# A change to a kernel

A Trainium2 kernel in raw Bass. Each change is traced through the code before it is run; then its result is given, and at the end why.

## The inputs

From the reference program:

~~~python
D_MODEL = 1024
BATCH = 1
SEQ = 512
DEPTH = 2
N_META = 16
N_EVEN = (DEPTH + 1) // 2
N_ODD = DEPTH // 2
S5_WIDTH = D_MODEL // 2
S5_GROUP = 16
S5_GROUPS = S5_WIDTH // S5_GROUP
S5_STATE = 64
S5_DT_MIN = 0.001
S5_DT_MAX = 0.1
SB_HEAD_DIM = 64
SB_WIDTH = D_MODEL // 2
SB_HEADS = SB_WIDTH // SB_HEAD_DIM
SB_BLOCK = 128
HG_WIDTH = D_MODEL
HG_DK = 128
HG_HEADS = HG_WIDTH // HG_DK
HG_DV = HG_WIDTH // HG_HEADS
HG_CHUNK = 64
D_FF = 4 * D_MODEL
IN_AB = S5_WIDTH + 3 * SB_WIDTH
IN_C = 4 * HG_WIDTH
ALPHA = (2.0 * DEPTH) ** 0.25
BETA = (8.0 * DEPTH) ** -0.25
LN_EPS = 1e-5
RMS_EPS = 1e-6
kernel_name = 'hybrid_s5_stickbreak_hgrn2_deepnorm_meta'
~~~

The reference program's inputs, by name, type and shape:

~~~text
x: float32 [1, 512, 1024]
meta: float32 [16, 1024]
w_in_ab: float32 [1, 1024, 2048]
s5_lam_re: float32 [1, 32, 64]
s5_lam_im: float32 [1, 32, 64]
s5_log_dt: float32 [1, 32]
s5_b_re: float32 [1, 32, 64, 16]
s5_b_im: float32 [1, 32, 64, 16]
s5_c_re: float32 [1, 32, 16, 64]
s5_c_im: float32 [1, 32, 16, 64]
s5_d: float32 [1, 32, 16]
s5_w_glu: float32 [1, 512, 512]
s5_b_glu: float32 [1, 512]
w_out_ab: float32 [1, 1024, 1024]
w_in_c: float32 [1, 1024, 4096]
hgrn_gamma: float32 [2, 1024]
hgrn_norm_g: float32 [1, 1024]
w_out_c: float32 [1, 1024, 1024]
ln_mix_g: float32 [2, 1024]
ln_mix_b: float32 [2, 1024]
mlp_w_up: float32 [2, 1024, 4096]
mlp_b_up: float32 [2, 4096]
mlp_w_down: float32 [2, 4096, 1024]
mlp_b_down: float32 [2, 1024]
ln_mlp_g: float32 [2, 1024]
ln_mlp_b: float32 [2, 1024]
~~~

## The kernel

This version passes the check below. Parts that the changes do not touch are left out, as marked.

~~~python
from contextlib import ExitStack
import concourse.bass as bass
from concourse import mybir
ALU = mybir.AluOpType
ACT = mybir.ActivationFunctionType
F32 = mybir.dt.float32
F32R = mybir.dt.float32r
I32 = mybir.dt.int32
P = 128
D = 1024
KC = D // P
SEQ, NMETA = 512, 16
L = SEQ + NMETA
LH = L // 2
LPAD = 640
LEAD = 112
# ... lines 17 to 20 left out
CH = 4
NCH = L // CH
NBLK = 5
NPAIR = 4
# ... lines 25 to 30 left out
STAGES = {}
# ... lines 32 to 34 left out
    for name, slots, tiles in [
        ("uqk", 6, 12), ("v", 2, 2 * NBLK), ("glu", 1, 4), ("out_ab", 4, 8),
        ("up00", 8, 16), ("down00", 8, 8), ("up01", 8, 16), ("down01", 8, 8),
        *layer1, ("g", 4, 8), ("out_c", 4, 8),
        ("up10", 8, 16), ("down10", 8, 8), ("up11", 8, 16), ("down11", 8, 8),
    ]:
# ... lines 41 to 52 left out
    for name, (_, _, _, tiles) in STAGES.items():
# ... lines 54 to 59 left out
FREE = 1
NROWS = 13
BIG = 1.0e30
UNIT_A = 432
UNIT = (UNIT_A, 400, 512)
NUNIT = 6 * NPAIR
class Chain:
    def __init__(self, eng, sem):
        self.eng, self.sem, self.count = eng, sem, 0
    def step(self, ins):
        ins.then_inc(self.sem, 1)
        self.count += 1
    def settle(self):
        self.eng.wait_ge(self.sem, self.count)
def trunk(nc, x, meta, w_in_ab, s5_lam_re, s5_lam_im, s5_log_dt, s5_b_re, s5_b_im, s5_c_re, s5_c_im,
          s5_d, s5_w_glu, s5_b_glu, w_out_ab, w_in_c, hgrn_gamma, hgrn_norm_g, w_out_c,
          ln_mix_g, ln_mix_b, mlp_w_up, mlp_b_up, mlp_w_down, mlp_b_down, ln_mlp_g, ln_mlp_b, out):
    with ExitStack() as ctx:
        def sb(name, shape, dt=F32, where=ctx):
            return where.enter_context(nc.sbuf_tensor(name, shape, dt))
        def sem(name):
# ... lines 81 to 90 stand in the diff
        hh = sb("hh", [P, KC, LEAD + L], F32R)[:, :, LEAD:]
        hl = sb("hl", [P, KC, LEAD + L], F32R)[:, :, LEAD:]
# ... lines 93 to 97 left out
        tmp = sb("tmp", [P, 2, L])
        tmq = sb("tmq", [P, 2, L])
        total = sb("total", [P, L])
        ident = sb("ident", [P, P])
# ... lines 102 to 104 left out
        cols_b = sb("cols_b", [P, 112])
        lbp = sb("lbp", [P, 8, 8])
        m0 = ExitStack()
# ... lines 108 to 122 stand in the diff
        m0x = ExitStack()
        x_tok = sb("x_tok", [P, 4, D], F32, m0x)
        meta_tok = sb("meta_tok", [NMETA, D], F32, m0x)
        m0x.close()
        er = sb("er", [P, 16, NCH], F32, m0a)
        ei = sb("ei", [P, 16, NCH], F32, m0a)
# ... lines 129 to 131 left out
        ntri = sb("ntri", [P, P], F32, m0b)
        nones = sb("nones", [P, P], F32, m0b)
        hide = sb("hide", [P, UNIT_A], F32, m0b)
        hide0 = sb("hide0", [P, 4 * NMETA], F32, m0b)
        ident_r = sb("ident_r", [P, P], F32R, m0b)
        hide_r = sb("hide_r", [P, UNIT_A], F32R, m0b)
        hide0_r = sb("hide0_r", [P, 4 * NMETA], F32R, m0b)
        al = sb("al", [P, 2, 512], F32, m0b)
        sp = sb("sp", [P, 6, 512], F32, m0b)
        sp0 = sb("sp0", [P, 2, 4 * NMETA], F32, m0b)
        w0 = sb("w0", [P, 2, 4 * NMETA], F32, m0b)
# ... lines 143 to 148 left out
        def carve(src, at, shape):
            n = 1
            for k in shape:
                n *= k
# ... lines 153 to 160 stand in the diff
        m1k = ExitStack()
        kd = sb("kd", [P, 8, LEAD + L], F32, m1k)[:, :, LEAD:]
# ... lines 163 to 166 left out
        on = kd
# ... lines 168 to 175 left out
        same = sb("same", [P, P], F32, m1)
# ... lines 177 to 187 left out
        pb = ctx.enter_context(nc.psum_tensor("pb", [P, 8, 512], F32))
# ... lines 189 to 193 left out
        def halves(ap):
            return ap.rearrange("p (a c) -> p a c", a=2)
# ... lines 196 to 212 left out
        att_consts = sem("att_consts")
# ... lines 214 to 219 left out
        mix_hi = sem("mix_hi")
        mix_ready = sem("mix_ready")
# ... lines 222 to 239 left out
        par_dve = sem("par_dve")
        par_act = sem("par_act")
# ... lines 242 to 250 stand in the diff
        added = sem("added")
        rotated = sem("rotated")
        kern_done = sem("kern_done")
        kt_copied = sem("kt_copied")
        ss_ready = sem("ss_ready")
        y_done = sem("y_done")
        s5_y = sem("s5_y")
        ge_in = sem("ge_in")
        ge_gate = sem("ge_gate")
        ge_step = sem("ge_step")
        y_ready = sem("y_ready")
        gate_ready = sem("gate_ready")
        glu_out = sem("glu_out")
        z0_ready = sem("z0_ready")
        l0_ready = sem("l0_ready")
        sp0_ready = sem("sp0_ready")
        acc0_ready = sem("acc0_ready")
        w0_ready = sem("w0_ready")
        pv0_done = sem("pv0_done")
        mask_r = sem("mask_r")
# ... lines 271 to 277 left out
        o_hi = sem("o_hi")
# ... lines 279 to 303 left out
        def emptied(name, t):
            by, n = EMPTIED[STAGES[name][2] + t]
            return emptied_by[by], n
        def free_bank(name, t):
            by, n = EMPTIED[STAGES[name][2] + t - 2]
            return emptied_by[by], n
        def out_bank(t, half):
# ... lines 311 to 344 stand in the diff
                for name, (s0, slots, t0, tiles) in STAGES.items():
                    if s0 <= c < s0 + slots:
                        sp_.wait_ge(tile_done, t0 + tiles * (c - s0 + 1) // slots)
# ... lines 348 to 396 left out
        def _(pool):
# ... lines 398 to 406 left out
            def lows_ln(n):
# ... lines 408 to 424 left out
                if n < 3:
                    for m in range(KC):
                        pool.wait_ge(ln_out, 8 * n + m + 1)
                        pool.wait_ge(ln_hi, 8 * n + m + 1)
                        pool.tensor_tensor(flat(name, hl[:, m, :]), flat(name, h[:, m, :]),
                                           flat(name, hh[:, m, :].bitcast(F32)), ALU.subtract).then_inc(ready, 1)
            pool.memset(ident[:, :], 0.0).then_inc(consts, 1)
            pool.wait_ge(consts, 1)
            pool.affine_select(out=ident[:, :], in_=ident[:, :], compare_op=ALU.not_equal, fill=1.0,
# ... lines 434 to 436 left out
            low(0)
            low(1)
# ... lines 439 to 454 stand in the diff
            pool.memset(hide0[:, :], 0.0).then_inc(att_consts, 1)
            pool.wait_ge(att_consts, 4)
            pool.affine_select(out=ntri[:, :], in_=ntri[:, :], compare_op=ALU.is_ge, fill=0.0,
                               base=0, pattern=[[-1, P]], channel_multiplier=1).then_inc(att_consts, 1)
            for c0 in (16, 160):
                pool.affine_select(out=hide[:, c0:c0 + P], in_=hide[:, c0:c0 + P], compare_op=ALU.is_gt, fill=-BIG,
                                   base=0, pattern=[[1, P]], channel_multiplier=-1).then_inc(att_consts, 1)
            hide0_v = hide0[:, :].rearrange("p (a b) -> p a b", a=4)
            pool.affine_select(out=hide0_v, in_=hide0_v, compare_op=ALU.is_gt, fill=-BIG,
                               base=0, pattern=[[0, 4], [1, NMETA]], channel_multiplier=-1).then_inc(att_consts, 1)
            pool.affine_select(out=hide[:, 0:16], in_=hide[:, 0:16], compare_op=ALU.is_gt, fill=-BIG,
                               base=P - NMETA, pattern=[[1, NMETA]], channel_multiplier=-1).then_inc(att_consts, 1)
            pool.wait_ge(att_consts, 9)
            pool.affine_select(out=hide[:, 0:16], in_=hide[:, 0:16], compare_op=ALU.is_ge, fill=-BIG,
                               base=NMETA - P, pattern=[[0, NMETA]], channel_multiplier=1).then_inc(att_consts, 1)
            for i in range(NPAIR):
                y = uqk[:, i, :]
                pool.wait_ge(s5_y, 4 + FREE)
                pool.tensor_tensor(ga[:, :], y, y, ALU.mult).then_inc(ge_step, 1)
                pool.wait_ge(ge_step, i * 5 + 1)
                pool.tensor_scalar(ga[:, :], ga[:, :], 0.044715, 1.0, ALU.mult, ALU.add).then_inc(ge_step, 1)
                pool.wait_ge(ge_step, i * 5 + 2)
                pool.tensor_tensor(ga[:, :], ga[:, :], y, ALU.mult).then_inc(ge_step, 1)
                pool.wait_ge(ge_step, i * 5 + 3)
                pool.tensor_scalar(ga[:, :], ga[:, :], -GATE_MAX / 1.5957691216057308, None, ALU.max).then_inc(ge_in, 1)
# ... lines 480 to 488 stand in the diff
                lows(name)
# ... lines 490 to 496 left out
            def out_low(i):
                pool.wait_ge(mix_hi, 4 + i + 1)
# ... lines 499 to 511 left out
        def _(pe):
# ... lines 513 to 525 left out
            def run(name, rh, rl, ready_=None, order=None, cols_=256, kcs=KC, first=0, between=None):
                s0, slots, t0, tiles = STAGES[name]
# ... lines 528 to 543 left out
            def run_after(name, n):
                s0, _, t0, _ = STAGES[name]
# ... lines 546 to 561 left out
            def run_tok(name, starts, pieces=None):
                s0, slots, t0, _ = STAGES[name]
# ... lines 564 to 626 left out
            pe.transpose(pb[:, 5, 0:112], lin_b[:, :], ident[0:112, 0:112]).then_inc(rows_t, 1)
# ... lines 628 to 630 left out
            for ri in range(2):
                for q in range(4):
                    mm = pe.transpose(pb[:, 6 + ri, q * P:(q + 1) * P], cn[:, ri, q].rearrange("p d c -> p (d c)"),
                                      ident[:, :])
# ... lines 635 to 722 stand in the diff
                         [(0, 200, 128, 128), (200, 400, 128, 328)],
                         [(0, 256, 0, NMETA), (256, 512, 0, NMETA + 256)]][s]
                for first, (c0, c1, k0, q0) in enumerate(parts):
                    for hd, ps in enumerate(halves_of):
                        pe.matmul(pb[:, 2 * s + hd, c0:c1], uqk[ps, i + 8, k0:k0 + P], uqk[ps, i + 4, q0:q0 + c1 - c0],
                                  start=first == 0, stop=False, skip_group_check=True)
                c, mask = [(288, hide_r[:, 0:288]), (P, hide_r[:, 16:144]), (P - NMETA, hide_r[:, 32:144])][s]
                for hd in range(2):
                    pe.matmul(pb[:, 2 * s + hd, 0:c], ident_r[:, :], mask, start=False, stop=False,
                              skip_group_check=True).then_inc(z_ready, 1)
            def acc(g):
                i, n, s, hd, ps = head(g)
# ... lines 735 to 743 left out
                elif s == 1:
                    later(128, 256, sa[:, 160:288], False)
                    pe.wait_ge(later_ready, 4 * i + hd + 1)
                    mm = later(256, 400, lb[:, hd, :], True)
                else:
                    later(112, 240, sb_[:, 0:P], False)
                    pe.wait_ge(later_ready, 4 * i + hd + 3)
                    mm = later(240, 512, lc[:, hd, :], True)
                mm.then_inc(acc_ready, 1)
# ... lines 753 to 780 stand in the diff
            pv_pair(NUNIT // 2 - 1)
            run("glu", hh, hl, lambda n: (y_ready, n + 1), cols_=512, kcs=4)
            run("out_ab", hh, hl, lambda n: (o_evac, n + 2) if n < 4 else (mix_ready, n - 3),
# ... lines 784 to 787 left out
            def keys(i):
                pe.wait_ge(f_ke, 2 * i + 2)
                pe.wait_ge(*emptied(f"q{i // 2}", i % 2))
# ... lines 791 to 804 left out
            def chunk_sums(i):
                vc = slice(i * P, (i + 1) * P)
# ... lines 807 to 815 left out
            def head_output(i):
                vc = slice(i * P, (i + 1) * P)
# ... lines 818 to 895 left out
        def _(act):
# ... lines 897 to 903 left out
            def run(name, empty):
                s0, slots, t0, tiles = STAGES[name]
# ... lines 906 to 933 left out
            act.activation(pt[:, 0, :], cols_b[:, 96:112], ACT.Exp).then_inc(par_act, 1)
            act.wait_ge(par_dve, 2)
            act.activation(pt[:, 3, :], pt[:, 1, :], ACT.Exp).then_inc(par_act, 1)
            act.activation(lbp[:, 3, :], lbp[:, 1, :], ACT.Exp).then_inc(par_act, 1)
            act.activation(lbp[:, 4, :], lbp[:, 2, :], ACT.Exp).then_inc(par_act, 1)
            act.wait_ge(par_dve, 3)
            act.activation(pt[:, 6, :], pt[:, 5, :], ACT.Sin).then_inc(par_act, 1)
# ... lines 941 to 946 stand in the diff
                    j, k = divmod(t, NBLK)
                    n = rows(k)
# ... lines 949 to 989 stand in the diff
                me.step(act.activation(a, a, ACT.Exp, scale=-1.0))
                me.settle()
                return act.activation(a, a, ACT.Ln, bias=1.0)
            def pre(g):
# ... lines 994 to 998 left out
                softplus_part(al[:, g % 2, 0:c], pb[:, n, 0:c]).then_inc(l_ready, 1)
            def weigh(g):
# ... lines 1001 to 1004 left out
                    act.wait_ge(pv_done, g - 2 - g % 2)
# ... lines 1006 to 1012 stand in the diff
                me.settle()
# ... lines 1014 to 1032 stand in the diff
                if n == 4:
                    gelu_gate(i)
            weigh(NUNIT - 2)
            weigh(NUNIT - 1)
            outputs(NPAIR - 1)
# ... lines 1038 to 1045 left out
            s0, _, t0, per = STAGES["glu"]
            for m in range(per):
                e = tmp[:, (t0 + m) % 2, :]
                act.wait_ge(*emptied("glu", m))
                me.step(act.activation(e, e, ACT.Exp, scale=-1.0))
                me.settle()
                me.step(act.activation(e, e, ACT.Ln, bias=1.0))
                me.settle()
                act.activation(e, e, ACT.Exp, scale=-1.0).then_inc(gate_ready, 1)
# ... lines 1055 to 1061 stand in the diff
                me.settle()
                act.activation(o, o, ACT.Exp, scale=-0.5).then_inc(guessed, 1)
            def run_ln(n, bias=None):
                name = LN_STAGE[n]
                s0, slots, t0, tiles = STAGES[name]
# ... lines 1067 to 1096 left out
            def mlp(layer):
                for half in range(2):
                    c0 = 64 + 32 * layer + 16 * half
# ... lines 1100 to 1104 left out
            def f_gate(n):
# ... lines 1106 to 1113 left out
                act.activation(lf[:, :], e, ACT.Ln, bias=lbp[:, 5, n:n + 1],
                               scale=lbp[:, 6, n:n + 1]).then_inc(f_ln, 1)
# ... lines 1116 to 1202 left out
        def _(dve):
            me = Chain(dve, dve_self)
            TT, TS, STT = dve.tensor_tensor, dve.tensor_scalar, dve.scalar_tensor_tensor
# ... lines 1206 to 1230 left out
            def step(ins):
                me.step(ins)
                me.settle()
# ... lines 1234 to 1307 left out
            def powers_times(o, k1, srcr, srci, neg, done):
                t = carve(scratch, 0, [16, k1, 16])
                pr, pi = (pw[:, k, :, 0:k1].unsqueeze(3).broadcast_to([P, 16, k1, 16]) for k in range(2))
                xr, xi = (v.unsqueeze(2).broadcast_to([P, 16, k1, 16]) for v in (srcr, srci))
                step(TT(o[:, 0], pr, xr, ALU.mult))
                step(TT(t, pi, xi, ALU.mult))
                step(TT(o[:, 0], o[:, 0], t, ALU.subtract))
                step(TT(o[:, 1], pr, xi, ALU.mult))
                step(TT(t, pi, xr, ALU.mult))
                if neg:
                    line1 = o[:, 1].rearrange("p a b c -> p (a b c)")
                    STT(line1, line1, -1.0, t.rearrange("p a b c -> p (a b c)"), ALU.mult, ALU.subtract).then_inc(done, 1)
                else:
                    TT(o[:, 1], o[:, 1], t, ALU.add).then_inc(done, 1)
                dve.wait_ge(done, 1)
            for g, ps in enumerate(halves_of):
# ... lines 1324 to 1330 stand in the diff
            n = 1
            while n < NCH:
                m = min(n, NCH - n)
                wr, wi = (ew[:, k, :].unsqueeze(2).broadcast_to([P, 16, m]) for k in (0, 1))
# ... lines 1335 to 1342 left out
                if n < NCH:
# ... lines 1344 to 1346 left out
                    me.step(TT(ew[:, 0, :], ew[:, 2, :], ew[:, 3, :], ALU.subtract))
                    step(TS(ew[:, 1, :], ew[:, 4, :], 2.0, None, ALU.mult))
            dve.wait_ge(c_turned, 1)
            for ri in range(2):
                for g, ps in enumerate(halves_of):
# ... lines 1352 to 1392 stand in the diff
                    dve.wait_ge(y_done, q - 1)
                me.step(TT(va, eq, vb, ALU.mult))
                step(TT(vc, fq, vd, ALU.mult))
                step(TT(sr, va, vc, ALU.subtract))
                me.step(TT(va, eq, vd, ALU.mult))
                step(TT(vc, fq, vb, ALU.mult))
                TT(si, va, vc, ALU.add).then_inc(ss_ready, 1)
# ... lines 1400 to 1406 stand in the diff
                dve.wait_ge(l_ready, g + 1)
                if g >= 6:
                    dve.wait_ge(acc_ready, g - 3)
                STT(sp[:, n, 0:c], pb[:, n, 0:c], 0.0, al[:, g % 2, 0:c], ALU.max, ALU.add).then_inc(sp_ready, 1)
            def later_a(g, hd):
# ... lines 1412 to 1416 left out
            def later_b(g, i, hd):
                a, b, o = sp[:, hd, :], sp[:, 2 + hd, :], lc[:, hd, :]
                dve.wait_ge(sp_ready, g + 1)
                dve.wait_ge(later_ready, 4 * i + hd + 1)
                me.step(TT(o[:, 0:P], b[:, P:256], a[:, 160:288], ALU.add))
# ... lines 1422 to 1431 stand in the diff
                soft(g)
                if s == 0:
# ... lines 1434 to 1442 stand in the diff
            outputs_low(NPAIR - 1)
            t0 = STAGES["glu"][2]
            for m in range(5):
                if m < 4:
                    dve.wait_ge(tile_done, t0 + m + 1)
                    TS(halves(tmp[:, (t0 + m) % 2, :]), dense("glu", m), cols_b[:, 48 + m:49 + m], -GATE_MAX,
                       ALU.add, ALU.max).then_inc(emptied_by["dve"], 1)
# ... lines 1450 to 1461 stand in the diff
                    hm = flat(name, h[:, t, :])
                    wait_tile(name, t)
                    STT(hm, hm, ALPHA, flat(name, tmp[:, (t0 + t) % 2, :]), ALU.mult, ALU.add).then_inc(tmp_free, 1)
            def inv_sqrt(guess, x_, t, o, n):
# ... lines 1466 to 1469 left out
            def layer_norm(n, scale, bias=None):
                name = LN_STAGE[n]
                t0 = STAGES[name][2]
# ... lines 1473 to 1498 left out
                for t in range(4, KC - 1):
# ... lines 1500 to 1503 left out
                    ins = TT(tot, tot, hm(t), ALU.add)
# ... lines 1505 to 1528 left out
            def hidden(name):
                t0 = STAGES[name][2]
# ... lines 1531 to 1679 left out
~~~

## The check

Each version is built for the chip and then run in the instruction-level simulator with its race detector on. The run must end, and the outputs must be finite and agree with the reference within bounds. A version can fail by a data race, a semaphore race, a deadlock, NaN or inf, wrong values, a read of memory that it has not written, or a refusal by the build. The simulator fills memory that was never written with NaN and refuses most reads of bytes that still belong to an earlier tile.

## Change 1, to the kernel above

~~~diff
--- before.py
+++ after.py
@@ -81,10 +81,9 @@
             return ctx.enter_context(nc.semaphore(name))
         h = sb("h", [P, KC, L])
         mi = ExitStack()
-        btt = sb("btt", [P, 2, 4, P], F32, mi)
-        kt = sb("kt", [P, 2, 4, CH, 32], F32, mi)
-        bt = sb("bt", [P, 2, 4, CH, 32], F32, mi)
-        b0r = sb("b0r", [P, 2, 4, CH, 32], F32, mi)
+        btt = sb("btt", [P, 2, CH, P], F32, mi)
+        kt = sb("kt", [P, 2, CH, 32], F32, mi)
+        bt = sb("bt", [P, 2, 2, CH, 4, 32], F32, mi)
         cm = sb("cm", [P, 2, 2, 4, 5, 32], F32, mi)
         ss = sb("ss", [P, 2, 2, 4, NCH + 1], F32, mi)
         mi.close()
@@ -108,15 +107,15 @@
         uqk = sb("uqk", [P, 12, L], F32, m0)
         v0 = sb("v0", [P, NBLK, 512], F32, m0)
         m0a = ExitStack()
-        pw = sb("pw", [P, 2, 16, 5], F32, m0a)
-        bb = sb("bb", [P, 2, 16, 16], F32, m0a)
         cn = sb("cn", [P, 2, 4, 2, 64], F32, m0a)
-        co = sb("co", [P, 2, 16, 16], F32, m0a)
         lin_a = sb("lin_a", [P, P], F32, m0a)
         lin_b = sb("lin_b", [112, P], F32, m0a)
+        bb = sb("bb", [P, 2, 16, 16], F32, m0a)
+        co = sb("co", [P, 2, 16, 16], F32, m0a)
+        pw = sb("pw", [P, 2, 16, 5], F32, m0a)
         ldt = sb("ldt", [112, 2], F32, m0a)
         pt = sb("pt", [P, 26, 16], F32, m0a)
-        wb = sb("wb", [P, 2, 16, CH, 16], F32, m0a)
+        wb = sb("wb", [P, 2, CH, 16, 16], F32, m0a)
         wc = sb("wc", [P, 2, 16, 5, 16], F32, m0a)
         group = sb("group", [P, 2], F32, m0a)
         ew = sb("ew", [P, 5, 16], F32, m0a)
@@ -153,8 +152,6 @@
             names = [f"a{k}" for k in range(len(shape))]
             return src[:, at:at + n].rearrange(f"p ({' '.join(names)}) -> p {' '.join(names)}", **dict(zip(names, shape)))
         ga, ge = tmq[:, 0, :], tmq[:, 1, :]
-        uj = [w.rearrange("p (a c) -> p a c", a=4)
-              for w in (tmp[:, 0, :], tmp[:, 1, :], total[:, :])]
         rt = [tmq[:, par, :].rearrange("p (a c) -> p a c", a=4) for par in range(2)]
         m1 = ExitStack()
         v1 = sb("v1", [P, NBLK, D], F32, m1)
@@ -242,9 +239,8 @@
         c_turned = sem("c_turned")
         wb_ready = sem("wb_ready")
         wc_ready = sem("wc_ready")
-        zeroed = sem("zeroed")
         bt_ready = sem("bt_ready")
-        uj_ready = sem("uj_ready")
+        decays_ready = sem("decays_ready")
         cm_ready = sem("cm_ready")
         bt_turned = sem("bt_turned")
         btt_copied = sem("btt_copied")
@@ -311,34 +307,16 @@
             return (4, 5, 7, 6)[t] if half else t
         block = ctx.enter_context(nc.Block())
         halves_of = [slice(0, 64), slice(64, 128)]
-        def decays(eng, q):
-            eng.memset(rt[q % 2][:, :, 0:1], 0.0)
-            return eng.tensor_copy(rt[q % 2][:, :, 1:NCH],
-                                    pt[:, 18, 4 * q:4 * q + 4].unsqueeze(2).broadcast_to([P, 4, NCH - 1]))
-        def blocks(eng, o, x_, n):
-            return eng.tensor_tensor(o.rearrange("p a k (g c) -> p (a k) g c", g=2),
-                                      x_.rearrange("p a k c -> p (a k) c").unsqueeze(2).broadcast_to([P, n, 2, 16]),
-                                      group[:, :].unsqueeze(1).unsqueeze(3).broadcast_to([P, n, 2, 16]), ALU.mult)
-        def b_blocks(eng, q):
-            for ri in range(2):
-                ins = blocks(eng, bt[:, ri], wb[:, ri, 4 * q:4 * q + 4], 4 * CH)
-            ins.then_inc(bt_ready, 1)
-            eng.wait_ge(bt_ready, q + 1)
-            for ri in range(2):
-                ins = eng.tensor_copy(b0r[:, ri], bt[:, ri, :, 0:1, :].broadcast_to([P, 4, CH, 32]))
-            return ins
-        def c_blocks(eng, q):
-            for ri in range(2):
-                ins = blocks(eng, cm[:, q % 2, ri], wc[:, ri, 4 * q:4 * q + 4], 4 * 5)
-            return ins
+        def in_chunks(v):
+            return v.rearrange("p (c j) -> p c j", j=CH)
+        def by_token(v):
+            return v.rearrange("p (j c) -> p c j", j=CH)
         def squares(m):
             return sqs[:, :] if m == 0 else tmq[:, m % 2, :]
         def gain_shift(n, m):
             layer, which = divmod(n, 2)
             g, b = 32 * which + 8 * layer + m, 32 * which + 16 + 8 * layer + m
             return cols_a[:, g:g + 1], cols_a[:, b:b + 1]
-        def y_bank(q):
-            return 4 if q == 3 else 6
         @block.sync
         def _(sp_):
             def free(c):
@@ -439,16 +417,7 @@
             lows("uqk")
             lows("v")
             pool.wait_ge(wb_ready, 1)
-            pool.wait_ge(wc_ready, 1)
-            for q in range(1, 4):
-                pool.wait_ge(bt_turned, q)
-                pool.wait_ge(kern_done, q)
-                b_blocks(pool, q)
-                if q >= 2:
-                    pool.wait_ge(y_done, q - 1)
-                    pool.wait_ge(ss_ready, q - 1)
-                decays(pool, q)
-                c_blocks(pool, q).then_inc(cm_ready, 1)
+            pool.wait_ge(c_turned, 1)
             pool.memset(ntri[:, :], -1.0).then_inc(att_consts, 1)
             pool.memset(nones[:, :], -1.0).then_inc(att_consts, 1)
             pool.memset(hide[:, :], 0.0).then_inc(att_consts, 1)
@@ -480,9 +449,10 @@
                 pool.wait_ge(ge_gate, i + 1)
                 pool.tensor_tensor(y, y, ge[:, :], ALU.mult).then_inc(ge_step, 1)
                 pool.wait_ge(ge_step, i * 5 + 4)
-                pool.tensor_copy(hh[:, i, :], y).then_inc(ge_step, 1)
+                pool.tensor_copy(in_chunks(hh[:, i, :]), by_token(y)).then_inc(ge_step, 1)
                 pool.wait_ge(ge_step, i * 5 + 5)
-                pool.tensor_tensor(hl[:, i, :], y, hh[:, i, :].bitcast(F32), ALU.subtract).then_inc(y_ready, 1)
+                pool.tensor_tensor(in_chunks(hl[:, i, :]), by_token(y), in_chunks(hh[:, i, :].bitcast(F32)),
+                                   ALU.subtract).then_inc(y_ready, 1)
             lows("glu")
             lows_ln(0)
             for name in ["up00", "down00", "up01"]:
@@ -635,88 +605,98 @@
             mm.then_inc(c_turned, 1)
             run_tok("v", [(min(b * P, L - P), P) for b in range(NBLK)])
             pe.wait_ge(*emptied("v", 9))
+            rows_of = [slice(32 * p, 32 * p + 32) for p in range(4)]
             def turn_b(q):
                 pe.wait_ge(bt_ready, q + 1)
+                if q >= 2:
+                    pe.wait_ge(kt_copied, q - 1)
+                for ri in range(2):
+                    for k in range(CH):
+                        mm = pe.transpose(pb[:, 4 + ri, k * P:(k + 1) * P], bt[:, q % 2, ri, k].rearrange("p a c -> p (a c)"), ident[:, :])
+                mm.then_inc(bt_turned, 1)
+            def inputs(q):
+                pe.wait_ge(btt_copied, q + 1)
                 if q:
-                    pe.wait_ge(kt_copied, q)
+                    pe.wait_ge(rotated, q)
                 for ri in range(2):
-                    for p in range(4):
-                        mm = pe.transpose(pb[:, 4 + ri, p * P:(p + 1) * P],
-                                          bt[:, ri, p].rearrange("p a b -> p (a b)"), ident[:, :])
-                mm.then_inc(bt_turned, 1)
+                    for k in range(CH):
+                        j = CH - 1 - k
+                        for p, ps in enumerate(rows_of):
+                            mm = pe.matmul(pb[:, p, ri * NCH:(ri + 1) * NCH], btt[ps, ri, k, :],
+                                           uqk[ps, q, j * NCH:(j + 1) * NCH], start=ri == 0 and k == 0,
+                                           stop=ri == 1 and k == CH - 1, skip_group_check=True)
+                mm.then_inc(added, 1)
+            def kernels(q):
+                pe.wait_ge(cm_ready, q + 1)
+                if q < 3:
+                    pe.wait_ge(btt_copied, q + 2)
+                for ri in range(2):
+                    for p, ps in enumerate(rows_of):
+                        mm = pe.matmul(pb[ps, 4, 0:P], bt[:, q % 2, ri, 0, p, :],
+                                       cm[:, q % 2, ri, p, 0:CH].rearrange("p a b -> p (a b)"),
+                                       start=ri == 0, stop=ri == 1, skip_group_check=True)
+                mm.then_inc(kern_done, 1)
             def outputs(q):
+                def y(t, p):
+                    return pb[rows_of[p], 6 + t // 2, (t % 2) * NCH:(t % 2 + 1) * NCH]
+                pe.wait_ge(kt_copied, q + 1)
+                if q:
+                    pe.wait_ge(s5_y, q + FREE)
+                for t in range(CH):
+                    for j in range(t + 1):
+                        for p, ps in enumerate(rows_of):
+                            pe.matmul(y(t, p), kt[ps, q % 2, t - j, :], uqk[ps, q, j * NCH:(j + 1) * NCH],
+                                      start=t % 2 == 0 and j == 0, stop=False, skip_group_check=True)
                 pe.wait_ge(ss_ready, q + 1)
-                pe.wait_ge(kt_copied, q + 1)
-                if 0 < q < 3:
-                    pe.wait_ge(s5_y, q + FREE)
-                for p in range(4):
-                    o = pb[:, y_bank(q) + p // 2, (p % 2) * NCH:(p % 2 + 1) * NCH]
-                    pe.matmul(o, kt[:, q % 2, p].rearrange("p a b -> p (a b)"), uj[q % 3][:, p, :],
-                              start=p % 2 == 0, stop=False, skip_group_check=True)
+                for t in range(CH):
                     for ri in range(2):
-                        mm = pe.matmul(o, cm[:, q % 2, ri, p, 1:5].rearrange("p a b -> p (a b)"),
-                                       ss[:, q % 2, ri, p, 0:NCH],
-                                       start=False, stop=(p % 2 == 1 and ri == 1), skip_group_check=True)
+                        for p in range(4):
+                            mm = pe.matmul(y(t, p), cm[:, q % 2, ri, p, 1 + t, :], ss[:, q % 2, ri, p, 0:NCH],
+                                           start=False, stop=t % 2 == 1 and ri == 1, skip_group_check=True)
                 mm.then_inc(y_done, 1)
             turn_b(0)
             for q in range(4):
-                pe.wait_ge(btt_copied, q + 1)
-                pe.wait_ge(uj_ready, q + 1)
-                if q:
-                    pe.wait_ge(rotated, q)
-                for ri in range(2):
-                    for p in range(4):
-                        mm = pe.matmul(pb[:, 2 * ri + p // 2, (p % 2) * NCH:(p % 2 + 1) * NCH], btt[:, ri, p, :],
-                                       uj[q % 3][:, p, :], start=p % 2 == 0, stop=p % 2 == 1, skip_group_check=True)
-                mm.then_inc(added, 1)
-                pe.wait_ge(cm_ready, q + 1)
-                for p in range(4):
-                    for ri in range(2):
-                        mm = pe.matmul(pb[:, 4, p * P:(p + 1) * P], b0r[:, ri, p].rearrange("p a b -> p (a b)"),
-                                       cm[:, q % 2, ri, p, 0:CH].rearrange("p a b -> p (a b)"),
-                                       start=(p == 0 and ri == 0), stop=(p == 3 and ri == 1), skip_group_check=True)
-                mm.then_inc(kern_done, 1)
+                inputs(q)
+                if q < 3:
+                    turn_b(q + 1)
                 if q:
                     outputs(q - 1)
-                if q < 3:
-                    turn_b(q + 1)
-            outputs(3)
+                kernels(q)
             pe.wait_ge(att_consts, 10)
             pe.wait_ge(mask_r, 3)
-            pe.wait_ge(rotated, 4)
-            pe.wait_ge(kt_copied, 4)
             def head(g):
                 i, n = divmod(g, 6)
                 s, hd = divmod(n, 2)
                 return i, n, s, hd, slice(64 * hd, 64 * hd + 64)
             def z0():
-                pe.wait_ge(s5_y, 3 + FREE)
-                for hd8 in range(8):
-                    i, hd = divmod(hd8, 2)
-                    ps = slice(64 * hd, 64 * hd + 64)
-                    pe.matmul(pb[:, 6 + hd, NMETA * i:NMETA * (i + 1)], uqk[ps, i + 8, 0:P], uqk[ps, i + 4, 0:NMETA],
-                              start=i == 0, stop=False, skip_group_check=True)
-                for hd in range(2):
-                    mm = pe.matmul(pb[:, 6 + hd, 0:4 * NMETA], ident_r[:, :], hide0_r[:, :], start=False, stop=False,
+                pe.wait_ge(s5_y, 4 + FREE)
+                for hd, ps in enumerate(halves_of):
+                    for i in range(NPAIR):
+                        c0 = 64 * hd + NMETA * i
+                        pe.matmul(pb[:, 6, c0:c0 + NMETA], uqk[ps, i + 8, 0:P], uqk[ps, i + 4, 0:NMETA],
+                                  start=hd == 0 and i == 0, stop=False, skip_group_check=True)
+                    mm = pe.matmul(pb[:, 6, 64 * hd:64 * hd + 64], ident_r[:, :], hide0_r[:, :], start=False, stop=False,
                                    skip_group_check=True)
                 mm.then_inc(z0_ready, 1)
             def acc0():
                 pe.wait_ge(sp0_ready, 1)
-                for hd in range(2):
-                    mm = pe.matmul(pb[:, 6 + hd, 0:4 * NMETA], ntri[:, :], sp0[:, hd, :], start=False, stop=True,
-                                   skip_group_check=True)
+                mm = pe.matmul(pb[:, 6, 0:P], ntri[:, :], sp0[:, :, :].rearrange("p a b -> p (a b)"), start=False, stop=True,
+                               skip_group_check=True)
                 mm.then_inc(acc0_ready, 1)
             def pv0():
                 pe.wait_ge(w0_ready, 1)
-                for hd8 in range(8):
-                    i, hd = divmod(hd8, 2)
-                    mm = pe.matmul(pb[64 * hd:64 * hd + 64, 7, NMETA * i:NMETA * (i + 1)], v0[:, 0, 64 * hd8:64 * hd8 + 64],
-                                   w0[:, hd, NMETA * i:NMETA * (i + 1)], start=i == 0, stop=i == 3, skip_group_check=True)
+                for i in range(NPAIR):
+                    for hd, ps in enumerate(halves_of):
+                        h8 = 2 * i + hd
+                        mm = pe.matmul(pb[ps, 6, 256 + NMETA * i:256 + NMETA * (i + 1)], v0[:, 0, 64 * h8:64 * h8 + 64],
+                                       w0[:, hd, NMETA * i:NMETA * (i + 1)], start=i == 0, stop=i == 3, skip_group_check=True)
                 mm.then_inc(pv0_done, 1)
             def z_pair(j):
                 i, s = divmod(j, 3)
-                if j == 2:
-                    pe.wait_ge(s5_y, 4 + FREE)
+                if j < 2:
+                    pe.wait_ge(rotated, 4)
+                elif j == 2:
+                    pe.wait_ge(kt_copied, 4)
                 if j >= 3:
                     pe.wait_ge(w_ready, 2 * j - 4)
                 parts = [[(0, 16, L - P, 512), (16, 160, 384, 384), (160, 432, 256, 256)],
@@ -753,28 +733,29 @@
             def pv_pair(j):
                 i, s = divmod(j, 3)
                 pe.wait_ge(w_ready, 2 * j + 2)
-                if j == 0:
-                    pe.wait_ge(w0_ready, 1)
-                elif s == 0:
+                if j and s == 0:
                     pe.wait_ge(o_evac, i)
                 parts = [[(496, 4, 0, 16), (368, 3, 16, 160), (240, 2, 160, 432)], [(112, 1, 0, 400)], [(0, 0, 0, 512)]][s]
                 for n, (c0, b, w0_, w1) in enumerate(parts):
                     for hd, ps in enumerate(halves_of):
                         h8 = 2 * i + hd
-                        mm = pe.matmul(pb[ps, 6 + i % 2, c0:512], v0[:, b, 64 * h8:64 * h8 + 64],
+                        mm = pe.matmul(pb[ps, 7 - i % 2, c0:512], v0[:, b, 64 * h8:64 * h8 + 64],
                                        w_att[:, (2 * j + hd) % 4, w0_:w1], start=s == 0 and n == 0, stop=s == 2,
                                        skip_group_check=True)
                 mm.then_inc(pv_done, 2)
-            z0()
             z_pair(0)
-            acc0()
             z_pair(1)
+            outputs(3)
             for j in range(NUNIT // 2):
                 acc(2 * j)
                 acc(2 * j + 1)
                 if j == 0:
+                    z0()
+                if j == 1:
+                    acc0()
+                if j == 2:
                     pv0()
-                else:
+                if j:
                     pv_pair(j - 1)
                 if j + 2 < NUNIT // 2:
                     z_pair(j + 2)
@@ -941,6 +922,9 @@
             act.activation(pt[:, 7, :], pt[:, 5, :], ACT.Sin, scale=0.5).then_inc(par_act, 1)
             act.preload_act_table_set(exp_ln)
             def to_uqk(t, o, par):
+                if t < 4:
+                    return act.activation(uqk[:, t, :].rearrange("p (j a c) -> p a c j", j=CH, a=2),
+                                          o.rearrange("p a (c j) -> p a c j", j=CH), ACT.Copy)
                 return act.activation(halves(uqk[:, t, :]), o, ACT.Copy, scale=64.0 ** -0.5 if t // 4 == 1 else 1.0)
             def to_tok(dst, rows=lambda k: P):
                 def empty(t, o, par):
@@ -949,41 +933,53 @@
                     return act.activation(dst[0:n, k, j * 256:(j + 1) * 256], pb[0:n, 2 * par, 0:256], ACT.Copy)
                 return empty
             run("uqk", to_uqk)
-            def u_rows(q):
-                for p in range(4):
-                    ut = uqk[32 * p:32 * p + 32, q, :].rearrange("p (c j) -> p c j", j=CH)
-                    for k in range(CH):
-                        ins = act.activation(uj[q % 3][32 * k:32 * k + 32, p, :], ut[:, :, CH - 1 - k], ACT.Copy)
-                ins.then_inc(uj_ready, 1)
-            act.wait_ge(*emptied("uqk", 11))
-            u_rows(0)
-            u_rows(1)
             run("v", to_tok(v0))
-            act.wait_ge(zeroed, 1)
-            for q in range(4):
+            def apart(o, x_):
+                for g in range(2):
+                    ins = act.activation(o[:, :, :, 16 * g:16 * g + 16], x_, ACT.Copy, scale=group[:, g:g + 1])
+                return ins
+            def b_apart(q):
+                if q >= 2:
+                    act.wait_ge(kern_done, q - 1)
+                apart(bt[:, q % 2].rearrange("p r k a c -> p (r k) a c"),
+                      wb[:, :, :, 4 * q:4 * q + 4].rearrange("p r k a c -> p (r k) a c")).then_inc(bt_ready, 1)
+            def b_turned(q):
                 act.wait_ge(bt_turned, q + 1)
                 if q:
                     act.wait_ge(added, q)
                 for ri in range(2):
                     ins = act.activation(btt[:, ri].rearrange("p a b -> p (a b)"), pb[:, 4 + ri, :], ACT.Copy)
                 ins.then_inc(btt_copied, 1)
+            def c_and_decays(q):
+                if q >= 2:
+                    act.wait_ge(y_done, q - 1)
+                    act.wait_ge(ss_ready, q - 1)
+                apart(cm[:, q % 2].rearrange("p r a k c -> p r (a k) c"),
+                      wc[:, :, 4 * q:4 * q + 4].rearrange("p r a k c -> p r (a k) c")).then_inc(cm_ready, 1)
+                act.activation(rt[q % 2][:, :, 1:NCH], pt[:, 18, 4 * q:4 * q + 4].unsqueeze(2).broadcast_to([P, 4, NCH - 1]),
+                               ACT.Copy).then_inc(decays_ready, 1)
+            act.wait_ge(wb_ready, 1)
+            b_apart(0)
+            act.wait_ge(wc_ready, 1)
+            c_and_decays(0)
+            b_turned(0)
+            b_apart(1)
+            for q in range(4):
+                if q < 3:
+                    b_turned(q + 1)
                 act.wait_ge(kern_done, q + 1)
                 if q >= 2:
                     act.wait_ge(y_done, q - 1)
-                for k in range(CH):
-                    ins = act.activation(
-                        kt[32 * k:32 * k + 32, q % 2, :, CH - 1 - k:CH, :],
-                        pb[32 * k:32 * k + 32, 4, :].rearrange("p (a t c) -> p a t c", a=4, t=CH)[:, :, 0:k + 1, :],
-                        ACT.Copy)
-                ins.then_inc(kt_copied, 1)
+                act.activation(kt[:, q % 2].rearrange("p a b -> p (a b)"), pb[:, 4, 0:P], ACT.Copy).then_inc(kt_copied, 1)
+                if q < 3:
+                    c_and_decays(q + 1)
                 if q < 2:
-                    if q == 1:
-                        act.wait_ge(y_done, 1)
-                    u_rows(q + 2)
-            act.wait_ge(att_consts, 10)
-            act.activation(ident_r[:, :], ident[:, :], ACT.Copy).then_inc(mask_r, 1)
-            act.activation(hide_r[:, :], hide[:, :], ACT.Copy).then_inc(mask_r, 1)
-            act.activation(hide0_r[:, :], hide0[:, :], ACT.Copy).then_inc(mask_r, 1)
+                    b_apart(q + 2)
+                if q == 1:
+                    act.wait_ge(att_consts, 10)
+                    act.activation(ident_r[:, :], ident[:, :], ACT.Copy).then_inc(mask_r, 1)
+                    act.activation(hide_r[:, :], hide[:, :], ACT.Copy).then_inc(mask_r, 1)
+                    act.activation(hide0_r[:, :], hide0[:, :], ACT.Copy).then_inc(mask_r, 1)
             def softplus_part(a, x_):
                 me.step(act.activation(a, x_, ACT.Abs))
                 me.settle()
@@ -1006,7 +1002,7 @@
                 act.activation(w_att[:, g % 4, 0:c], pb[:, n, 0:c], ACT.Exp).then_inc(w_ready, 1)
             def outputs(i):
                 act.wait_ge(pv_done, 6 * i + 6)
-                act.activation(hh[:, i + 4, 16:L], pb[:, 6 + i % 2, :], ACT.Copy).then_inc(o_hi, 1)
+                act.activation(hh[:, i + 4, 16:L], pb[:, 7 - i % 2, :], ACT.Copy).then_inc(o_hi, 1)
             def gelu_gate(i):
                 act.wait_ge(ge_in, i + 1)
                 me.step(act.activation(ge[:, :], ga[:, :], ACT.Exp, scale=-2.0 * 0.7978845608028654))
@@ -1014,19 +1010,22 @@
                 me.step(act.activation(ge[:, :], ge[:, :], ACT.Ln, bias=1.0))
                 me.settle()
                 act.activation(ge[:, :], ge[:, :], ACT.Exp, scale=-1.0).then_inc(ge_gate, 1)
-            act.wait_ge(z0_ready, 1)
-            softplus_part(w0[:, :, :], pb[:, 6:8, 0:4 * NMETA]).then_inc(l0_ready, 1)
+            def softplus_0():
+                act.wait_ge(z0_ready, 1)
+                softplus_part(w0[:, :, :], pb[:, 6, 0:P].rearrange("p (a b) -> p a b", a=2)).then_inc(l0_ready, 1)
             for g in range(NUNIT):
                 i, n = divmod(g, 6)
                 pre(g)
-                if g == 1:
-                    act.wait_ge(acc0_ready, 1)
-                    act.activation(w0[:, :, :], pb[:, 6:8, 0:4 * NMETA], ACT.Exp).then_inc(w0_ready, 1)
                 if g >= 2:
                     weigh(g - 2)
                 if g == 3:
+                    softplus_0()
+                if g == 5:
+                    act.wait_ge(acc0_ready, 1)
+                    act.activation(w0[:, :, :], pb[:, 6, 0:P].rearrange("p (a b) -> p a b", a=2), ACT.Exp).then_inc(w0_ready, 1)
+                if g == 7:
                     act.wait_ge(pv0_done, 1)
-                    act.activation(hh[:, 4:8, 0:NMETA], pb[:, 7, 0:4 * NMETA].rearrange("p (a b) -> p a b", a=4),
+                    act.activation(hh[:, 4:8, 0:NMETA], pb[:, 6, 256:256 + 4 * NMETA].rearrange("p (a b) -> p a b", a=4),
                                    ACT.Copy).then_inc(o_hi, 1)
                 if i and n == 2:
                     outputs(i - 1)
@@ -1055,7 +1054,7 @@
             high(s0 + 2)
             for m in range(4):
                 act.wait_ge(glu_out, m + 1)
-                act.activation(hh[:, m, :], uqk[:, m, :], ACT.Copy).then_inc(mix_hi, 1)
+                act.activation(in_chunks(hh[:, m, :]), by_token(uqk[:, m, :]), ACT.Copy).then_inc(mix_hi, 1)
             def guess_inv_sqrt(x_, o, ready_, n):
                 act.wait_ge(ready_, n)
                 me.step(act.activation(o, x_, ACT.Ln))
@@ -1324,7 +1323,7 @@
                 me.step(dve.memset(group[ps, g:g + 1], 1.0))
                 me.step(dve.memset(group[ps, 1 - g:2 - g], 0.0))
             me.settle()
-            powers_times(wb, CH, bb[:, 0], bb[:, 1], False, wb_ready)
+            powers_times(wb.rearrange("p r k a c -> p r a k c"), CH, bb[:, 0], bb[:, 1], False, wb_ready)
             step(dve.tensor_copy(ew[:, 0:2, :], pt[:, 21:23, :]))
             step(dve.memset(er[:, :, 0:1], 1.0))
             step(dve.memset(ei[:, :, 0:1], 0.0))
@@ -1352,41 +1351,31 @@
                     me.step(dve.tensor_copy(co[ps, ri], pb[ps, 6 + ri, :].rearrange("p (a g c) -> p a g c", a=16, g=2)[:, :, g, :]))
             me.settle()
             powers_times(wc, 5, co[:, 0], co[:, 1], True, wc_ready)
-            decays(dve, 0)
+            dve.memset(rt[0][:, :, 0:1], 0.0)
+            me.step(dve.memset(rt[1][:, :, 0:1], 0.0))
             dve.wait_ge(tile_done, STAGES["glu"][2])
-            b_blocks(dve, 0)
-            dve.memset(kt[:, :, :, :, :].rearrange("p a b c d -> p (a b c d)"), 0.0).then_inc(zeroed, 1)
-            c_blocks(dve, 0).then_inc(cm_ready, 1)
             me.step(dve.memset(ss[:, 0, :, :, 0:1], 0.0))
             step(dve.memset(ss[:, 1, :, :, 0:1], 0.0))
-            def pairs(v):
-                return halves(v.rearrange("p a c -> p (a c)"))
             def line(v):
                 return v.rearrange("p a c -> p (a c)")
             def outputs(q):
                 dve.wait_ge(y_done, q + 1)
-                for p in range(4):
-                    ps = slice(32 * p, 32 * p + 32)
-                    ut = uqk[ps, q, :].rearrange("p (c j) -> p c j", j=CH)
-                    for t in range(CH):
-                        ins = STT(ut[:, :, t], ut[:, :, t], cols_b[ps, 52 + q:53 + q],
-                                  pb[32 * t:32 * t + 32, y_bank(q) + p // 2, (p % 2) * NCH:(p % 2 + 1) * NCH],
-                                  ALU.mult, ALU.add)
-                ins.then_inc(s5_y, 1)
-            xr, xi = pb[:, 0:2, 0:LH], pb[:, 2:4, 0:LH]
+                y = halves(uqk[:, q, :])
+                STT(y, y, cols_b[:, 52 + q:53 + q], pb[:, 6:8, 0:LH], ALU.mult, ALU.add).then_inc(s5_y, 1)
+            xr, xi = pb[:, 0:4, 0:NCH], pb[:, 0:4, NCH:2 * NCH]
             va, vb, vc, vd = (vq[:, k] for k in range(4))
             for q in range(4):
                 eq, fq = er[:, 4 * q:4 * q + 4, :], ei[:, 4 * q:4 * q + 4, :]
                 sr, si = (ss[:, q % 2, k, :, 1:NCH + 1] for k in range(2))
                 dve.wait_ge(added, q + 1)
-                me.step(TT(pairs(va), pairs(eq), xr, ALU.mult))
-                me.step(TT(pairs(vb), pairs(fq), xi, ALU.mult))
-                me.step(TT(pairs(vc), pairs(eq), xi, ALU.mult))
-                TT(pairs(vd), pairs(fq), xr, ALU.mult).then_inc(rotated, 1)
+                me.step(TT(va, eq, xr, ALU.mult))
+                me.step(TT(vb, fq, xi, ALU.mult))
+                me.step(TT(vc, eq, xi, ALU.mult))
+                TT(vd, fq, xr, ALU.mult).then_inc(rotated, 1)
                 dve.wait_ge(rotated, q + 1)
                 me.step(TT(va, va, vb, ALU.add))
                 step(TT(vc, vc, vd, ALU.subtract))
-                dve.wait_ge(cm_ready, q + 1)
+                dve.wait_ge(decays_ready, q + 1)
                 me.step(dve.tensor_tensor_scan(line(vb), line(rt[q % 2]), line(va), 0.0, ALU.mult, ALU.add))
                 step(dve.tensor_tensor_scan(line(vd), line(rt[q % 2]), line(vc), 0.0, ALU.mult, ALU.add))
                 if q >= 2:
@@ -1400,7 +1389,6 @@
                 dve.wait_ge(ss_ready, q + 1)
                 if q:
                     outputs(q - 1)
-            outputs(3)
             def soft(g):
                 n = g % 6
                 c = UNIT[n // 2]
@@ -1422,10 +1410,12 @@
                 TT(o[:, P:272], b[:, 256:400], lb[:, hd, :], ALU.add).then_inc(later_ready, 1)
             def outputs_low(i):
                 dve.wait_ge(o_hi, i + 2)
-                TT(hl[:, i + 4, 16:L], pb[:, 6 + i % 2, :], hh[:, i + 4, 16:L].bitcast(F32),
+                TT(hl[:, i + 4, 16:L], pb[:, 7 - i % 2, :], hh[:, i + 4, 16:L].bitcast(F32),
                    ALU.subtract).then_inc(o_evac, 1)
-            dve.wait_ge(l0_ready, 1)
-            STT(sp0[:, :, :], pb[:, 6:8, 0:4 * NMETA], 0.0, w0[:, :, :], ALU.max, ALU.add).then_inc(sp0_ready, 1)
+            def soft_0():
+                dve.wait_ge(l0_ready, 1)
+                STT(sp0[:, :, :], pb[:, 6, 0:P].rearrange("p (a b) -> p a b", a=2), 0.0, w0[:, :, :], ALU.max,
+                    ALU.add).then_inc(sp0_ready, 1)
             for g in range(NUNIT):
                 i, n = divmod(g, 6)
                 s, hd = divmod(n, 2)
@@ -1434,9 +1424,13 @@
                     later_a(g, hd)
                 if s == 1:
                     later_b(g, i, hd)
-                if g == 4:
+                if g == 1:
+                    outputs(3)
+                if g == 3:
+                    soft_0()
+                if g == 7:
                     dve.wait_ge(o_hi, 1)
-                    TT(hl[:, 4:8, 0:NMETA], pb[:, 7, 0:4 * NMETA].rearrange("p (a b) -> p a b", a=4),
+                    TT(hl[:, 4:8, 0:NMETA], pb[:, 6, 256:256 + 4 * NMETA].rearrange("p (a b) -> p a b", a=4),
                        hh[:, 4:8, 0:NMETA].bitcast(F32), ALU.subtract).then_inc(o_evac, 1)
                 if i and n == 3:
                     outputs_low(i - 1)
@@ -1450,12 +1444,13 @@
                 if m >= 1:
                     n = m - 1
                     dve.wait_ge(gate_ready, n + 1)
-                    TT(uqk[:, n, :], uqk[:, n, :], tmp[:, (t0 + n) % 2, :], ALU.mult).then_inc(glu_out, 1)
+                    TT(by_token(uqk[:, n, :]), by_token(uqk[:, n, :]), in_chunks(tmp[:, (t0 + n) % 2, :]), ALU.mult).then_inc(glu_out, 1)
                     dve.wait_ge(glu_out, n + 1)
                     dve.sem_inc(tmp_free, 1)
             for m in range(4):
                 dve.wait_ge(mix_hi, m + 1)
-                TT(hl[:, m, :], uqk[:, m, :], hh[:, m, :].bitcast(F32), ALU.subtract).then_inc(mix_ready, 1)
+                TT(in_chunks(hl[:, m, :]), by_token(uqk[:, m, :]), in_chunks(hh[:, m, :].bitcast(F32)),
+                   ALU.subtract).then_inc(mix_ready, 1)
             def residual(name):
                 _, _, t0, tiles = STAGES[name]
                 for t in range(tiles):
~~~

### Trace

1. The hunks, in order.
 - `kt`, `bt`, `wb` get new shapes; `b0r` goes; `bt` is doubled. `m0a` is reordered to `cn, lin_a, lin_b, bb, co, pw`.
 - `uj`, `zeroed`, `uj_ready` go; `decays_ready` comes.
 - Pool drops the block building and starts the attention constants after `wb_ready` and `c_turned`. Its GELU tail uses `by_token` and `in_chunks`.
 - PE gets `inputs`, `kernels` and `outputs` over the 32-row slices of `rows_of`. `z0`, `acc0`, `pv0` move to bank 6 and later in the loop; `pv_pair` uses bank `7 - i % 2`.
 - ACT stores uqk tiles 0..3 phase-major, builds `bt`, `cm` and the decays, and writes the masks at `q == 1`.
 - DVE reads `pb[:, 0:4]` and `pb[:, 6:8]`; `outputs(3)` moves to `g == 1`, `soft_0` to `g == 3`, the meta low part to `g == 7`.

2. Layout. L=528, CH=4, NCH=132. ACT writes token a·264+4c+j at column j·132+a·66+c, so chunk 66a+c of phase j. `y(t, p)` is bank 6+t//2, column (t%2)·132. `halves(uqk)` against `pb[:, 6:8, 0:264]` gives phase t at the same column. The glu product, `mix_hi`, `mix_ready` and Pool's two writes all pair `by_token(uqk)` with `in_chunks`. No consumer of tiles 0..3 in the printed lines keeps the old order.

3. Arithmetic. `inputs` pairs power k with phase 3-k. `kernels` gives rows = 32 inputs of p, columns (t,c) = 128. `outputs` adds K[t-j]·u_j for j ≤ t and `cm[..., 1 + t]` times the entering state. `apart` scales both halves by `group` columns holding 0 or 1, so every element of `bt` and `cm` is written. The views `(r k) a c` and `r (a k) c` merge with single strides. A per-partition scale on ACTIVATE is allowed by the Trainium skill's ScalarE page.

4. Accumulation bits. In `inputs`, bank p starts only at ri=0,k=0; the ri=1 columns 132..263 find clear bits and overwrite. In `outputs`, t=0,j=0 starts bank 6 per quadrant, t=1 overwrites clear bits, t=2 starts bank 7. In `kernels`, each p starts its own quadrant. `z0` starts once and `acc0` adds. `pv0` starts in bank 6 only after `w0_ready`, so the cleared bits belong to finished data.

5. Do row tiles collide? `inputs` gives each row tile its own bank. `outputs` sends row tile p to quadrant p of one bank. The PSUM page of the Trainium skill measures the TensorE collision for one bank and quadrant; these quadrants differ, though its quoted vendor text says bank. `z0` puts both 64-row tiles in bank 6 at all quadrants, with the full-row `ident_r` matmul between them. Rows 64..127 follow a full-array instruction, so the two row tiles are not adjacent. This stays the less certain place.

6. S5 semaphores. Prologue: `bt_ready` 1, `cm_ready` 1, `btt_copied` 1, `bt_ready` 2.
 - q=0: PE `inputs(0)` makes added=1, then `turn_b(1)`. ACT raises `btt_copied` to 2, `kernels(0)` goes, kt_copied=1, then c(1), b(2).
 - q=1: `turn_b(2)` needs bt_ready 3 and kt_copied 1, both there. `outputs(0)` needs ss_ready 1, and DVE has decays_ready 1. `kernels(1)` needs btt_copied 3, which needs bt_turned 3 and added 2: issued earlier.
 - q=2: ACT c(3) waits y_done 2 and ss_ready 2; PE `outputs(1)` waits s5_y 2, from DVE's `outputs(0)` after ss_ready 2.
 - q=3: `kernels(3)` needs cm_ready 4, met; kt_copied 4 follows.
 No cycle.

7. Reuse. `bt[0]` is rewritten after kern_done 1, `cm[0]` after y_done 1, `kt[0]` after y_done 1, `rt[0]` after ss_ready 1, `btt` after added q. Bank 4: transposes follow kt_copied, kernels follow btt_copied. Banks 0..3 wait `rotated`. `rt` column 0 is memset once by DVE, and ACT writes only 1..131, disjoint bytes.

8. Overlay with `hh`. ACT now writes `bt` and `cm` without DVE's `tile_done` wait. Is `v` still reading hh? `b_apart(0)` follows `run("v", ...)`, which evacuates all ten v tiles, up to tile 22, the same count as `STAGES["glu"][2]`. `ss` keeps DVE's wait. Pool's hh and hl writes wait s5_y 5, after y_done 4.

9. Overlay of `m0b` on `m0a`; the line opening `m0b` is left out, taken as starting at the same base. `m0a`: cn 0–4096, lin_a –4608, lin_b –5120, bb –7168, co –9216, pw –9856. `m0b`: ntri, nones, hide, hide0 to 3008, all in cn, which `c_turned` frees. ident_r, hide_r, hide0_r reach 5504, over lin and bb, freed by PE order and `wb_ready`. `al` 5504–9600 lies over bb, co, pw, finished at `wc_ready`, though DVE may still scan with er and ei further up. `sp` from 9600 covers pt and wb; ACT's last reads of them precede `l_ready`. This reorder closes the early mask writes.

10. Attention order. PE: z(0), z(1), outputs(3), acc 0,1, z0, z(2), acc 2,3, acc0, pv(0), z(3), acc 4,5, pv0, pv(1). DVE `outputs(3)` at g=1 needs only l_ready 2 and y_done 4. `z0` then has s5_y 5. ACT g=3 makes l0_ready after weigh(1); DVE g=3 makes sp0_ready; ACT g=5 takes acc0 after weigh(3), and pre(6) needs z(3) with w_ready 2. ACT g=7 waits pv0_done, which sits after acc(5), already met by DVE g=5. DVE g=7 issues soft(7) before its o_hi wait. No cycle.

11. Banks 6 and 7. pv i=0 uses bank 7, after `z0` saw s5_y 5. i=1 uses bank 6 with o_evac 1, the meta low part. i=2 uses bank 7 with o_evac 2, i=3 bank 6 with o_evac 3. o_hi goes 1 at g=7 and 2 at g=8, as `outputs_low(0)` expects. In bank 6 ACT and DVE alternate by l0_ready, sp0_ready, acc0_ready, w0_ready, pv0_done, o_hi. `out_ab` reaches banks 6 and 7 in its second half, after the o_evac 5 wait.

12. Weighing. The riskiest new accesses are the ones below the overlay, mask writes at `q == 1`, closed by `pool.wait_ge(c_turned, 1)` and `act.wait_ge(att_consts, 10)`, and the diagonal row tiles in one bank, closed by distinct quadrants. Counts, layouts and bits agree. The forecast is a pass, with some doubt left on row tiles and the unprinted overlay line.

Verdict before the run: it passes the check (chance of passing: 77 in 100).

### Result

The version failed with a data race.

~~~text
PsumBankConflict: PSUM bank conflict (core 0): PE WRITE(pb) and the earlier PE WRITE(pb) both use PSUM bank 6, partitions 0-31, and nothing orders them: the earlier instruction is PE instruction #1372 and engine PE is only synchronized with PE instructions through #1360. PSUM collision: two Tensor Engine matmuls from different row tiles (stationary operands at SBUF partitions 0 and 64, tiling mode 64x128) write the same PSUM bank quadrant (partitions 0-127 and 0-127) without ordering. The PE array runs different row tiles of one tiling mode concurrently; on trn2 this is NRT error 1004 (PSUM_COLLISION) at 4 or more fp32 columns per matmul and silently wrong sums at 1-2 columns.
Prior Instruction I-2167 :  PE Matmult out=[dt.float32@pb_set+3120:[[4096, 128], [1, 16]]] in=[dt.float32@uqk_set+3696:[[6336, 64], [1, 16]], dt.float32@uqk_set+5808:[[6336, 64], [1, 128]]] start_tensor_calc=False stop_tensor_calc=False tile_size=(64, 128) tile_position=(0, 0) 
Current Instruction I-2169 :  PE Matmult out=[dt.float32@pb_set+3136:[[4096, 128], [1, 16]]] in=[dt.float32@uqk_set+407616:[[6336, 64], [1, 16]], dt.float32@uqk_set+409728:[[6336, 64], [1, 128]]] start_tensor_calc=False stop_tensor_calc=False tile_size=(64, 128) tile_position=(64, 0) 
~~~

## Trying a fix

The message names two TensorE writes to bank 6. In `z0`, offset 3120 is 6·512 + 48, head 0 with i=3, from SBUF partitions 0-63. Offset 3136 is 6·512 + 64, head 1 with i=0, from partitions 64-127. Both outputs span all 128 partitions. Change 1 put both heads in bank 6, where banks 6 and 7 had kept them apart. Step 5 named this spot but trusted the full-row `ident_r` matmul between them; queue order is not a completion wait. The repair can make head 1 wait for head 0's completion. `z0_ready` can count both heads without moving the bank schedule. The other row tiles in the printed lines are apart: `inputs` by bank, `kernels` and `outputs` by quadrant, `z_pair` by bank; `pv0` and `pv_pair` use all rows.

~~~diff
--- before.py
+++ after.py
@@ -672,4 +672,6 @@
                 pe.wait_ge(s5_y, 4 + FREE)
                 for hd, ps in enumerate(halves_of):
+                    if hd:
+                        pe.wait_ge(z0_ready, 1)
                     for i in range(NPAIR):
                         c0 = 64 * hd + NMETA * i
@@ -678,5 +680,5 @@
                     mm = pe.matmul(pb[:, 6, 64 * hd:64 * hd + 64], ident_r[:, :], hide0_r[:, :], start=False, stop=False,
                                    skip_group_check=True)
-                mm.then_inc(z0_ready, 1)
+                    mm.then_inc(z0_ready, 1)
             def acc0():
                 pe.wait_ge(sp0_ready, 1)
@@ -1012,5 +1014,5 @@
                 act.activation(ge[:, :], ge[:, :], ACT.Exp, scale=-1.0).then_inc(ge_gate, 1)
             def softplus_0():
-                act.wait_ge(z0_ready, 1)
+                act.wait_ge(z0_ready, 2)
                 softplus_part(w0[:, :, :], pb[:, 6, 0:P].rearrange("p (a b) -> p a b", a=2)).then_inc(l0_ready, 1)
             for g in range(NUNIT):
~~~

Head 0's `ident_r` matmul now raises `z0_ready` to 1, and PE waits for it before the first head 1 matmul, so both row tiles are ordered. The second increment follows that wait, and ACT waits for 2, so it reads only after both heads. No wait cycle arises, because PE waits on work already issued. What remains is a hidden fault later, in the rotated use of banks 6 and 7 or in a left-out line; a pass is likely. Chance of passing: 85 in 100.

The patched version passed the check.

The run confirms that waiting for head 0's completion clears the only reported fault, though the patched version was not run on a chip. It cures the fault, since real order is added. One correction to "`kernels` and `outputs` by quadrant": in `kernels` both operands, `bt[:, ...]` and `cm[:, ...]`, use all rows, so it has no row tiles. Given up is any overlap of head 1 with head 0. The first increment could perhaps sit on head 0's last `uqk` matmul instead, which is the row tile that the message names; that form was not run.

## Why change 1 failed

The printed message and the Trainium skill's PSUM page decide the case: different row tiles of one tiling mode may not access one PSUM bank and quadrant at the same time, and software must synchronise them. Disjoint columns do not help. Before the change, `pb[:, 6 + hd, ...]` protected these lines by giving each head its own bank.

The same tiles of 16 columns issued back to back would raise error 1004 by the page's measurement. Whether a full-array matmul between them separates them on a chip was not run.

The trace in hindsight. Step 5 went wrong. It found the exact pair, then wrote "Rows 64..127 follow a full-array instruction, so the two row tiles are not adjacent". It took an intervening matmul for order between two row tiles without naming a source, and the printed code had no wait between the halves.

The diff showed the danger: the old `z0` wrote one bank per row tile, and the new one puts both in bank 6. `z_pair` still keeps `pb[:, 2 * s + hd, ...]`. The lost separation should have been counted as a protection removed.

Step 12 repeated the slip. It called the riskiest row tiles the "diagonal" ones, which write distinct quadrants, and let the `z0` pair go with "some doubt". Step 11's semaphore chain orders ACT, DVE and PE from one phase of bank 6 to the next, and says nothing about the two PE row tiles inside `z0`. Step 10's order of PE calls holds, and the patched version keeps it.

When a change merges matmul outputs into one PSUM bank, compare the SBUF start partitions of their operands: different row tiles of one tiling mode that share a bank and quadrant need a wait or an explicit drain between them, and an intervening full-array matmul should not be counted as one.
